# A change to a kernel

A Trainium2 kernel in Tile for eight cores. Each change is traced through the code before it is run; then its result is given, and at the end why.

## The inputs

From the reference program:

~~~python
D_MODEL = 1024
BATCH = 1
SEQ = 256
DEPTH = 2
GRID_W = 64
CTX_LEN = 256
N_HEADS = 8
N_KV_HEADS = 2
HEAD_DIM = 64
GROUP = N_HEADS // N_KV_HEADS
WINDOW = 128
BLOCK = 128
ROPE_BASE = 10000.0
ROPE_FREQS = HEAD_DIM // 4
CONF_W = 256
CONF_K = 31
SC_W = 256
SC_K = 3
FN_W = 256
FN_GROUPS = 4
FN_GROUP_W = FN_W // FN_GROUPS
N_BRANCH = 4
Q_W = N_HEADS * HEAD_DIM
KV_W = N_KV_HEADS * HEAD_DIM
IN_SIZES = (Q_W, KV_W, KV_W, 2 * CONF_W, SC_W, SC_W, SC_W, FN_W, N_BRANCH * D_MODEL)
IN_W = Q_W + 2 * KV_W + 2 * CONF_W + 3 * SC_W + FN_W + N_BRANCH * D_MODEL
D_FF = 2816
FFN_K = 3
EPS = 1e-6
NEG_INF = -1e30
kernel_name = "hybrid_parallel_mixer_dit_block"
_drawn_inputs = setup_float32
def setup_float32(seed: int = 0) -> dict:
    key = jax.random.key(0)
    ks = jax.random.split(key, 25)
    D = D_MODEL
    def nrm(k, shape, s):
        return jax.random.normal(k, shape, jnp.float32) * s
    return {
        "x": nrm(ks[0], (BATCH, SEQ, D), 1.0),
        "c": nrm(ks[1], (BATCH, D), 1.0),
        "ctx": nrm(ks[2], (BATCH, CTX_LEN, D), 1.0),
        "c_ctx": nrm(ks[3], (D,), 1.0),
        "w_ada": nrm(ks[4], (DEPTH, D, 6 * D), 0.5 * D ** -0.5),
        "b_ada": nrm(ks[5], (DEPTH, 6 * D), 0.02),
        "g_mix": 1.0 + nrm(ks[6], (DEPTH, D), 0.02),
        "w_in": nrm(ks[7], (DEPTH, D, IN_W), D ** -0.5),
        "attn_sink": nrm(ks[8], (DEPTH, N_HEADS), 1.0),
        "conf_dw_w": nrm(ks[9], (DEPTH, CONF_K, CONF_W), CONF_K ** -0.5),
        "conf_dw_b": nrm(ks[10], (DEPTH, CONF_W), 0.02),
        "conf_ln_g": 1.0 + nrm(ks[11], (DEPTH, CONF_W), 0.02),
        "conf_ln_b": nrm(ks[12], (DEPTH, CONF_W), 0.02),
        "sc_w": nrm(ks[13], (DEPTH, SC_K, SC_W), SC_K ** -0.5),
        "w_br_attn": nrm(ks[14], (DEPTH, Q_W, D), Q_W ** -0.5),
        "w_br_conf": nrm(ks[15], (DEPTH, CONF_W, D), CONF_W ** -0.5),
        "w_br_sconv": nrm(ks[16], (DEPTH, SC_W, D), SC_W ** -0.5),
        "w_br_fourier": nrm(ks[17], (DEPTH, FN_W, D), FN_W ** -0.5),
        "w_out": nrm(ks[18], (DEPTH, D, D), D ** -0.5),
        "g_ffn": 1.0 + nrm(ks[19], (DEPTH, D), 0.02),
        "w_up": nrm(ks[20], (DEPTH, D, 2 * D_FF), D ** -0.5),
        "ffn_dw_w": nrm(ks[21], (DEPTH, FFN_K, D_FF), FFN_K ** -0.5),
        "ffn_dw_b": nrm(ks[22], (DEPTH, D_FF), 0.02),
        "w_down": nrm(ks[23], (DEPTH, D_FF, D), D_FF ** -0.5),
        "g_final": 1.0 + nrm(ks[24], (D,), 0.02),
    }
def setup_float32(seed=0):
    import zlib
    import numpy as np
    out = dict(_drawn_inputs(seed))
    spreads = {}
    factors = {'ctx': 3.307,
     'g_mix': 4.827,
     'attn_sink': 8.0,
     'conf_dw_b': 64.0,
     'conf_ln_g': 200.0,
     'conf_ln_b': 200.0,
     'g_ffn': 20.199,
     'ffn_dw_b': 29.533,
     'g_final': 23.077}
    for name, (base, spread) in spreads.items():
        noise = np.random.default_rng([zlib.crc32(name.encode()), seed]).standard_normal(out[name].shape)
        drawn = base * np.exp(spread * noise) if base else spread * noise
        out[name] = __import__('jax').numpy.asarray(drawn.astype(out[name].dtype))
    for name, factor in factors.items():
        out[name] = (out[name] * factor).astype(out[name].dtype)
    return out
def setup_inputs():
    return {k: jnp.asarray(v).astype(jnp.bfloat16) for k, v in setup_float32(0).items()}
~~~

## The kernel

This version passes the check below. Parts that the changes do not touch are left out, as marked.

~~~python
import numpy as np
import ml_dtypes
from concourse import mybir
import concourse.bass as bass
bf = mybir.dt.bfloat16
f32 = mybir.dt.float32
i32 = mybir.dt.int32
AF = mybir.ActivationFunctionType
ALU = mybir.AluOpType
AX = mybir.AxisListType
E8 = ("core_a", "core_b", "hbm")
G = [list(range(8))]
EPS = 1e-6
C, X = 0, 1
def input_shard_spec():
    return {
        "c": (None, E8),
        "c_ctx": (E8,),
        "w_ada": (None, E8, None),
        "conf_dw_w": (None, None, E8),
        "conf_dw_b": (None, E8),
        "sc_w": (None, None, E8),
# ... lines 23 to 26 left out
        "w_br_conf": (None, None, E8),
        "w_br_sconv": (None, None, E8),
        "w_br_fourier": (None, None, E8),
        "w_out": (None, None, E8),
        "w_down": (None, E8, None),
    }
def const_tables():
    p = np.arange(128)
    ident = np.eye(128)
    perm = np.zeros((128, 128))
    for m in range(128):
        if m % 32 < 16:
            perm[m + 16, m] = -1.0
        else:
            perm[m - 16, m] = 1.0
    q, k = p[:, None], p[None, :]
    mask0 = np.where(k <= q, 0.0, -1e30)
    mask1 = np.where(k >= q, 0.0, -1e30)
    rep = (p[:, None] % 32 == np.arange(32)[None, :]).astype(float)
    t = np.arange(256)
    inv = 10000.0 ** (-np.arange(16) / 16.0)
    d = p % 64
    pos = np.where((d // 32 == 0)[:, None], (t // 64)[None, :], (t % 64)[None, :])
    ang = pos * inv[d % 16][:, None]
    s = np.arange(256)
    tok = 2 * np.pi * ((s[:, None] * s[None, :]) % 256) / 256.0
    ct = (np.cos(tok) / 16.0).reshape(2, 128, 256).transpose(1, 0, 2).reshape(128, 512)
    st = (np.sin(tok) / 16.0).reshape(2, 128, 256).transpose(1, 0, 2).reshape(128, 512)
    shared = np.concatenate(
        [ident, perm, mask0, mask1, rep, np.cos(ang), np.sin(ang), ct, st], axis=1
    )
    c = np.arange(64)
    per = np.zeros((8, 128, 72))
    for r in range(8):
        per[r, :, r] = 1.0
        a = 2 * np.pi * ((c[:, None] * (32 * (r % 2) + np.arange(32))[None, :]) % 64) / 64.0
        per[r, 0:64, 8:40] = np.cos(a) / 8.0
        per[r, 0:64, 40:72] = -np.sin(a) / 8.0
    return shared.astype(ml_dtypes.bfloat16), per.astype(ml_dtypes.bfloat16)
def kernel(tc, ins, outs):
    nc = tc.nc
    V, S, PE, GP, SP = nc.vector, nc.scalar, nc.tensor, nc.gpsimd, nc.sync
    sh_np, per_np = const_tables()
    sh_dram = nc.inline_tensor(sh_np, name="shared_consts")
    per_dram = nc.inline_tensor(per_np.reshape(8 * 128, 72), name="per_core_consts")
    pid = SP.partition_id()
    from contextlib import ExitStack
    with ExitStack() as es:
        W = es.enter_context(tc.sbuf_pool(name="weights", bufs=1))
        A = es.enter_context(tc.sbuf_pool(name="acts", bufs=1))
        T2 = es.enter_context(tc.sbuf_pool(name="temps", bufs=2))
        PS = es.enter_context(tc.psum_pool(name="psmm", bufs=4))
        PQ = es.enter_context(tc.psum_pool(name="pssm", bufs=4))
        uid = [0]
        def nm(base):
            uid[0] += 1
            return f"{base}{uid[0]}"
        def wt(shape, dt=bf, base="w", tag=None):
            n = nm(base)
            return W.tile(shape, dt, name=n, tag=tag if tag is not None else n)
        BUFS = {"h": 4, "yrc": 2, "yrs": 2, "yrf": 2, "yra": 2, "gate": 4, "ex8": 5, "pd": 1,
                "sr": 3, "us": 2, "ysc": 2, "yfn": 2, "ya": 2, "vt": 3, "qT": 2, "kT": 3, "m": 2, "gd": 2,
                "xsnd": 2, "msnd": 2, "ssnd": 2, "yconf": 2, "rb": 2, "s2": 2, "rs": 3}
        def at(shape, dt=bf, base="a"):
            n = nm(base)
            if base in BUFS:
                return A.tile(shape, dt, name=n, tag=base, bufs=BUFS[base])
            return A.tile(shape, dt, name=n, tag=n)
        ONE = ("mg1", "mg2", "mg12", "cxc", "csq", "dg", "gl", "xsq")
        def tt_(shape, dt, tag):
            return T2.tile(shape, dt, name=nm(tag), tag=tag, bufs=1 if tag in ONE else 2)
        def psum():
            return PS.tile([128, 512], f32, name=nm("ps"), tag="mm")
        def psq():
            return PQ.tile([128, 512], f32, name=nm("pq"), tag="sm")
        hist = []
        flow = {"depth": 0, "after": None}
        def load(out, in_):
            d = SP.dma_start(out=out, in_=in_)
            dep = mybir.DependencyInfo(mybir.DependencyClass.Sync, mybir.DependencyReason.DATA)
            if flow["depth"] and len(hist) >= flow["depth"]:
                tc.add_manual_dep(d.ins, hist[-flow["depth"]].ins.name, dep, reason="load window")
            if flow["after"] is not None:
                tc.add_manual_dep(d.ins, flow["after"].ins.name, dep, reason="load start")
                flow["after"] = None
            hist.append(d)
            return d
        def loada(out, in_):
            return S.dma_start(out=out, in_=in_)
        ccol = wt([128, 2])
        load(ccol[:, 0:1], ins["c"].rearrange("o p -> p o"))
        loada(ccol[:, 1:2], ins["c_ctx"].rearrange("(p o) -> p o", o=1))
        xt = [at([128, 2, 1024], bf, "h") for _ in range(2)]
        xo = [at([128, 2, 128], bf, "xo") for _ in range(2)]
        src = [ins["ctx"][0], ins["x"][0]]
        cst = wt([128, 2080])
        ident = cst[:, 0:128]
        ada0 = wt([128, 2048], tag="big2")
        loada(ada0[:], ins["w_ada"][0][:, 0:2048])
        load(cst[:, 0:128], sh_dram[:, 0:128])
        loada(xt[X][:], src[X].rearrange("(t p) d -> p t d", p=128))
        loada(xt[C][:], src[C].rearrange("(t p) d -> p t d", p=128))
        perm = cst[:, 128:256]
        masks = [cst[:, 256:384], cst[:, 384:512]]
        rep = cst[:, 512:544]
        cosr = cst[:, 544:800]
        sinr = cst[:, 800:1056]
        ct = cst[:, 1056:1568].rearrange("p (k t) -> p k t", k=2)
        st = cst[:, 1568:2080].rearrange("p (k t) -> p k t", k=2)
        rows_b = wt([96, 128])
        load(rows_b[:], ins["b_ada"].rearrange("l (i p) -> (l i) p", p=128))
        rows_g = wt([16, 128])
        rows_a = wt([24, 128])
        load(rows_g[:], ins["g_mix"].rearrange("l (k p) -> (l k) p", p=128))
        Win, Wgt, Wbr, Wo, Wup, Wdn = ([None, None] for _ in range(6))
        def load_in(l):
            w = ins["w_in"][l].rearrange("(k p) c -> p k c", p=128)
            Win[l] = wt([128, 8, 416], tag="Win")
            r32, r64 = pid * 32, pid * 64
            for o, n, off in (
                (0, 32, r32 + 1024), (32, 32, r32 + 768),
                (224, 64, r64), (288, 64, (pid // 4) * 64 + 512), (352, 64, (pid // 4) * 64 + 640),
                (96, 32, r32 + 1536), (64, 32, r32 + 1280),
                (192, 32, r32 + 1792), (128, 64, (pid // 2) * 64 + 2048),
            ):
                load(Win[l][:, :, o : o + n], w[:, :, bass.ds(off, n)])
                if l == 0 and o == 352:
                    load_small()
        def load_gt(l):
            w = ins["w_in"][l].rearrange("(k p) c -> p k c", p=128)
            Wgt[l] = wt([128, 8, 4, 128], tag="big0" if l else None)
            for i in (2, 3, 0, 1):
                for k in (0, 4):
                    load(Wgt[l][:, k : k + 4, i, :], w[:, k : k + 4, bass.ds(pid * 128 + 2304 + 1024 * i, 128)])
        rows_c = wt([16, 4, 32])
        rows_d = wt([8, 32])
        lnc = wt([128, 2, 2, 2])
        sinkb = wt([128, 2])
        per = wt([128, 72])
        rows_e = wt([8, 352])
        def load_small():
            for l in range(2):
                cw = ins["conf_dw_w"][l]
                load(rows_c[8 * l : 8 * l + 8, 0:3, :], cw[0:24].rearrange("(j i) c -> i j c", i=8))
                load(rows_c[8 * l : 8 * l + 7, 3, :], cw[24:31])
            load(rows_d[0:2, :], ins["conf_dw_b"][:, :])
            load(rows_d[2:8, :], ins["sc_w"].rearrange("l k c -> (l k) c"))
            load(sinkb[:], ins["attn_sink"].rearrange("l o -> (l o)").partition_broadcast(128))
            load(cst[:, 128:], sh_dram[:, 128:])
            load(per[:], per_dram[bass.ds(pid * 128, 128), :])
        def load_br(l):
            Wbr[l] = wt([128, 10, 128])
            Wo[l] = wt([128, 8, 128])
            load(Wbr[l][:, 4:6, :], ins["w_br_conf"][l].rearrange("(q h) c -> q h c", h=2))
            load(Wbr[l][:, 6:8, :], ins["w_br_sconv"][l].rearrange("(q h) c -> q h c", h=2))
            load(Wbr[l][:, 8:10, :], ins["w_br_fourier"][l].rearrange("(q h) c -> q h c", h=2))
            load(Wbr[l][:, 0:4, :], ins["w_br_attn"][l].rearrange("(q h) c -> q h c", h=4))
            load(Wo[l][:], ins["w_out"][l].rearrange("(k p) c -> p k c", p=128))
        def load_ffn(l):
            Wup[l] = wt([128, 8, 2, 352], tag="big1" if l else None)
            Wdn[l] = wt([128, 3, 1024], tag="big2" if l else None)
            w = ins["w_up"][l].rearrange("(k p) c -> p k c", p=128)
            for k in range(0, 8, 2):
                for v in range(2):
                    load(Wup[l][:, k : k + 2, v, :], w[:, k : k + 2, bass.ds(pid * 352 + 2816 * v, 352)])
            for j in range(3):
                n = 128 if j < 2 else 96
                load(Wdn[l][0:n, j, :], ins["w_down"][l][128 * j : 128 * j + n, :])
        V.memset(rows_c[:], 0.0)
        adar = [wt([128, 4096], tag="big0"), wt([128, 6144], tag="big1")]
        load_in(0)
        for s in (C, X):
            load(xo[s][:], src[s].rearrange("(t p) d -> p t d", p=128)[:, :, bass.ds(pid * 128, 128)])
        flow["depth"] = 3
        load_gt(0)
        for i in range(4):
            load(adar[0][:, 1024 * i : 1024 * i + 1024], ins["w_ada"][0][:, 2048 + 1024 * i : 3072 + 1024 * i])
        load(rows_a[0:16, :], ins["g_ffn"].rearrange("l (k p) -> (l k) p", p=128))
        load(rows_a[16:24, :], ins["g_final"].rearrange("(k p) -> k p", p=128))
        for i, nme in enumerate(("conf_ln_g", "conf_ln_b")):
            load(lnc[:, i, :, :], ins[nme].rearrange("l (q h) -> q l h", h=2))
        load(rows_e[0:6, :], ins["ffn_dw_w"].rearrange("l k c -> (l k) c"))
        load(rows_e[6:8, :], ins["ffn_dw_b"][:, :])
        load_br(0)
        load_ffn(0)
        flow["depth"] = 2
        for i in range(6):
            load(adar[1][:, 1024 * i : 1024 * i + 1024], ins["w_ada"][1][:, 1024 * i : 1024 * i + 1024])
        glu = [at([128, 264], bf, "glu") for _ in range(2)]
        cxb = [at([32, 258], bf, "cxb") for _ in range(2)]
        abf = [at([128, 3, 2, 258], bf, "abf") for _ in range(2)]
        stdz = [at([128, 2, 2], bf, "stdz") for _ in range(2)]
        for s in (C, X):
            V.memset(glu[s][:], 0.0)
            V.memset(cxb[s][:], 0.0)
            V.memset(abf[s][:], 0.0)
            V.memset(stdz[s][:], 0.0)
        ones = wt([128, 128])
        V.memset(ones[:], 1.0)
        onesf = wt([128, 128], f32)
        V.memset(onesf[:], 1.0)
        ones256 = wt([128, 128])
        V.memset(ones256[:], 1.0 / 256)
        ones256 = ones256[:]
# ... lines 231 to 247 left out
        def bcast_diag(y):
            dg = tt_([128, 2, 128], f32, "dg")
            for t in range(2):
                V.tensor_scalar(dg[:, t, :], identf[:], y[:, t : t + 1], None, ALU.mult)
            return dg
        def bcast_mm(dg):
            pb = psq()
            PE.matmul(pb[:, 0:256], lhsT=onesf[:], rhs=dg[:].rearrange("p t q -> p (t q)"), start=True, stop=True)
            return pb[:, 0:256]
        def exchange(stream, sends):
            with tc.collective(
                replica_groups=G, shared_outs=[d for d, _, _ in sends], sems=len(sends), stream=stream
            ) as cc:
                incs = []
                for (d, sr, kw), sem in zip(sends, cc.sems):
                    incs.append(cc.remote_dma_broadcast_einops(d, sr, remote_sem=sem, **kw))
                for (d, sr, kw), sem, inc in zip(sends, cc.sems, incs):
                    cc.wait_inc(sem, inc, acquire=[d])
        AG = dict(repeat="R p f -> S p R f")
        def AGP(h):
            return dict(repeat="R (p h) f -> S (R p) h f", sizes={"h": h})
        ET = mybir.EngineType
        es.enter_context(tc.manual_schedule(engines={ET.PE, ET.DVE, ET.Activation, ET.Pool}))
        th = tt_([128, 2], f32, "sil")
        S.activation(th[:], ccol[:], AF.Tanh, scale=0.5)
        hc_ = tt_([128, 2], f32, "silh")
        V.tensor_scalar(hc_[:], ccol[:], 0.5, None, ALU.mult)
        silc = wt([128, 2])
        V.scalar_tensor_tensor(silc[:], th[:], 1.0, hc_[:], ALU.add, ALU.mult)
        m0 = psq()
        for j in range(16):
            PE.matmul(m0[:, 2 * j : 2 * j + 2], lhsT=ada0[:, 128 * j : 128 * j + 128], rhs=silc[:], start=True, stop=True)
        m0s = at([128, 32], f32)
        V.tensor_copy(m0s[:], m0[:, 0:32])
# ... lines 282 to 291 left out
        for s in (X, C):
            ssq = tt_([128, 2], f32, "ssq")
            j0 = at([128, 1024], bf, "ex8")
            S.activation(j0[:], xt[s][:, 0, :], AF.Square, accum_out=ssq[:, 0:1])
            j1 = at([128, 1024], bf, "ex8")
            if s == X:
                V.scalar_tensor_tensor(j1[:], xt[s][:, 1, :], 1.0, xt[s][:, 1, :], ALU.mult, ALU.mult, accum_out=ssq[:, 1:2])
            else:
                S.activation(j1[:], xt[s][:, 1, :], AF.Square, accum_out=ssq[:, 1:2])
            _, y_ = rsqrt_cols(ssq[:], 2, 1.0 / 1024)
            dg0 = tt_([128, 2, 128], bf, "dg0")
            for t in range(2):
                V.tensor_scalar(dg0[:, t, :], ident, y_[:, t : t + 1], None, ALU.mult)
            for k2 in range(4):
                p = psum() if s == X else psq()
                pts_[s].append(p)
                for kk in range(2):
                    for t in range(2):
                        PE.matmul(
                            p[:, 256 * kk + 128 * t : 256 * kk + 128 * t + 128],
                            lhsT=xt[s][:, t, 128 * (2 * k2 + kk) : 128 * (2 * k2 + kk) + 128],
                            rhs=dg0[:, t, :], start=True, stop=True,
                        )
            if s == X:
                PE.matmul(colp[:, 0:96], lhsT=rows_b[:, :], rhs=ident[0:96, 0:96], start=True, stop=True)
                V.tensor_copy(bada[:], colp[:, 0:96])
                PE.matmul(colp[:, 96:112], lhsT=rows_g[:], rhs=ident[0:16, 0:16], start=True, stop=True)
                V.tensor_copy(gmixc[:], colp[:, 96:112])
        gmix = lambda l: gmixc[:, 8 * l : 8 * l + 8]
        m0f = wt([128, 32], f32)
        V.tensor_reduce(m0f[:], m0r[:].rearrange("p r j -> p j r"), AX.X, ALU.add)
        m0v = m0f[:].rearrange("p (i s) -> p s i", s=2)
        Amix = [[None, None], [None, None]]
        Bmix = [[None, None], [None, None]]
        Affn = [[None, None], [None, None]]
        gt1 = [[None, None], [None, None]]
        gt2 = [[None, None], [None, None]]
        Bb_mix, Bb_ffn = [None, None], [None, None]
        for s in (X, C):
            si = 1 - s
            b_ = wt([128, 8], f32)
            V.tensor_tensor(b_[:], m0v[:, si, 0:8], bada[:, 0:8], ALU.add)
            a_ = wt([128, 8], f32)
            V.scalar_tensor_tensor(a_[:], m0v[:, si, 8:16], 1.0, bada[:, 8:16], ALU.add, ALU.add)
            V.tensor_tensor(a_[:], a_[:], gmix(0), ALU.mult)
            Amix[0][s], Bmix[0][s] = a_, b_
        for s in (X, C):
            for k in range(8):
                p = pts_[s][k // 2][:, 256 * (k % 2) : 256 * (k % 2) + 256]
                a_, b_ = Amix[0][s][:, k : k + 1], Bmix[0][s][:, k : k + 1]
                if k % 2 == 0:
                    V.tensor_scalar(hT[0][s][:, k, :], p, a_, b_, ALU.mult, ALU.add)
                else:
                    S.activation(hT[0][s][:, k, :], p, AF.Identity, scale=a_, bias=b_)
        def load_xm(s):
            p = psq()
            for t in range(2):
                PE.matmul(p[:, 128 * t : 128 * t + 128], lhsT=xo[s][:, t, :], rhs=ident, start=True, stop=True)
            S.copy(xm[s][:], p[:, 0:256])
        cvc = wt([128, 16], f32)
        cdg = [wt([128, 8, 32]) for _ in range(2)]
        cdc = wt([32, 8], f32)
        sdg = wt([32, 6, 32])
        sinkf = wt([128, 2], f32)
        nsink = wt([128, 2], f32)
        onehot = per[:, 0:8]
        w2 = per[0:64, 8:72]
        def mk_cdg(l):
            V.tensor_tensor(
                cdg[l][:], rep.unsqueeze(1).broadcast_to([128, 8, 32]),
                cvc[:, 8 * l : 8 * l + 8].unsqueeze(2).broadcast_to([128, 8, 32]), ALU.mult,
            )
        def conv_params():
            cvp = psq()
            PE.matmul(cvp[:, 0:16], lhsT=rows_c[:].rearrange("i j c -> i (j c)"), rhs=ident[0:16, 0:16], start=True, stop=True)
            V.tensor_scalar(cvc[:], cvp[:, 0:16], 0.5, None, ALU.mult)
            mk_cdg(0)
            cdp = psq()
            PE.matmul(cdp[0:32, 0:8], lhsT=rows_d[:], rhs=ident[0:8, 0:8], start=True, stop=True)
            V.tensor_copy(cdc[:], cdp[0:32, 0:8])
            V.tensor_tensor(
                sdg[:], ident[0:32, 0:32].unsqueeze(1).broadcast_to([32, 6, 32]),
                cdc[:, 2:8].unsqueeze(2).broadcast_to([32, 6, 32]), ALU.mult,
            )
            V.tensor_copy(sinkf[:], sinkb[:])
            V.tensor_scalar(nsink[:], sinkb[:], -1.0, None, ALU.mult)
        def more_params():
            V.tensor_scalar(lnh[:], lnc[:].rearrange("p i l h -> p (i l h)"), 0.5, None, ALU.mult)
            colf = psq()
            PE.matmul(colf[:, 0:24], lhsT=rows_a[:, :], rhs=ident[0:24, 0:24], start=True, stop=True)
            V.tensor_copy(gfc24[:], colf[:, 0:24])
            ffp = psq()
            for j in range(3):
                n = 128 if j < 2 else 96
                PE.matmul(ffp[0:n, 8 * j : 8 * j + 8], lhsT=rows_e[:, 128 * j : 128 * j + n], rhs=ident[0:8, 0:8], start=True, stop=True)
            for j in range(3):
                n = 128 if j < 2 else 96
                V.tensor_scalar(ffc[0:n, j, :], ffp[0:n, 8 * j : 8 * j + 8], 0.5, None, ALU.mult)
        lnh = wt([128, 8], f32)
        gfc24 = wt([128, 24], f32)
        gffn = lambda l: gfc24[:, 8 * l : 8 * l + 8]
        gfin = gfc24[:, 16:24]
        ffc = wt([128, 3, 8], f32)
        fdg = [wt([128, 3, 3, 128]) for _ in range(2)]
        def mk_fdg(l):
            for j in range(3):
                n = 128 if j < 2 else 96
                for k in range(3):
                    V.tensor_scalar(fdg[l][0:n, j, k, 0:n], ident[0:n, 0:n], ffc[0:n, j, 3 * l + k : 3 * l + k + 1], None, ALU.mult)
        fbias = lambda l, j, n: ffc[0:n, j, 6 + l : 7 + l]
        full = wt([128, 2, 96], f32)
        def rest_mods(l):
            n, o = (32, 16) if l == 0 else (48, 48)
            mr = psq()
            for j in range(n):
                PE.matmul(mr[:, 2 * j : 2 * j + 2], lhsT=adar[l][:, 128 * j : 128 * j + 128], rhs=silc[:], start=True, stop=True)
            ms = at([128, 96], f32, "msnd")
            V.tensor_copy(ms[:, 0 : 2 * n], mr[:, 0 : 2 * n])
            mrr = at([128, 8, 2 * n], f32, "ex8")
            exchange("m", [(mrr[:], ms[:, 0 : 2 * n], AG)])
            mf = tt_([128, 96], f32, "mf")
            V.tensor_reduce(mf[:, 0 : 2 * n], mrr[:].rearrange("p r j -> p j r"), AX.X, ALU.add)
            V.tensor_tensor(
                full[:, :, o : o + n], mf[:, 0 : 2 * n].rearrange("p (i s) -> p s i", s=2),
                bada[:, o : o + n].unsqueeze(1).broadcast_to([128, 2, n]), ALU.add,
            )
            for v, dst in ((0, Bb_mix), (3, Bb_ffn)):
                if l == 0 and v == 0:
                    continue
                bb = wt([128, 8, 2])
                q = 48 * l + 8 * v
                V.tensor_copy(bb[:], full[:, :, q : q + 8].rearrange("p s k -> p k s"))
                dst[l] = bb
            for s in (C, X):
                si = 1 - s
                f = lambda v: full[:, si, 48 * l + 8 * v : 48 * l + 8 * v + 8]
                if l == 1:
                    a_ = wt([128, 8], f32)
                    V.scalar_tensor_tensor(a_[:], f(1), 1.0, gmix(1), ALU.add, ALU.mult)
                    Amix[1][s] = a_
                    if s == C:
                        continue
                a_ = wt([128, 8], f32)
                V.scalar_tensor_tensor(a_[:], f(4), 1.0, gffn(l), ALU.add, ALU.mult)
                Affn[l][s] = a_
                for v, dst, sc in ((2, gt1, 0.5), (5, gt2, 1.0)):
                    j_ = wt([128, 8], f32)
                    g_ = wt([128, 1], f32)
                    V.scalar_tensor_tensor(j_[:], f(v), sc, onehot, ALU.mult, ALU.mult, accum_out=g_[:])
                    dst[l][s] = g_
        def shift_rows(groups, bb, n):
            t = wt([2, n])
            o = 0
            for fn, wd in groups:
                p = psq()
                for k in range(8):
                    PE.matmul(p[0:2, 0:wd], lhsT=bb[:, k, :], rhs=fn(k), start=(k == 0), stop=(k == 7))
                S.copy(t[:, o : o + wd], p[0:2, 0:wd])
                o += wd
            return t
        def shift_ffn(l):
            return shift_rows([(lambda k: Wup[l][:, k, 0, :], 352), (lambda k: Wup[l][:, k, 1, :], 352)], Bb_ffn[l], 704)
        def shift_in(l):
            return shift_rows(
                [(lambda k: Win[l][:, k, :], 416), (lambda k: Wgt[l][:, k, :, :].rearrange("p g c -> p (g c)"), 512)],
                Bb_mix[l], 928,
            )
        class Late:
            pass
        def arrive(s, sr, xr, A_):
            h = at([128, 8, 256], bf, "h")
            for k in range(8):
                if k in (2, 4, 7):
                    S.activation(h[:, k, :], xr[:, k, :], AF.Identity, scale=A_[:, k : k + 1])
                else:
                    V.tensor_scalar(h[:, k, :], xr[:, k, :], A_[:, k : k + 1], None, ALU.mult)
            lt = Late()
            ssum = tt_([128, 2], f32, "ssum")
            V.tensor_reduce(ssum[:], sr[:].rearrange("p r t -> p t r"), AX.X, ALU.add)
            v, y = rsqrt_cols(ssum[:], 2, 1.0 / 1024)
            lt.y = y
            lt.dg = bcast_diag(y)
            V.tensor_tensor(stdz[s][:, :, 1 - s], v[:], y[:], ALU.mult)
            return h, lt
        def scales(s, lt):
            pb = bcast_mm(lt.dg)
            pr = psq()
            for t in range(2):
                PE.matmul(pr[0:2, 128 * t : 128 * t + 128], lhsT=stdz[s][:, t, :], rhs=ident, start=True, stop=True)
            s2 = at([2, 256], bf, "s2")
            S.copy(s2[:], pr[0:2, 0:256])
            rb = at([128, 256], f32, "rb")
            V.tensor_copy(rb[:], pb)
            lt.rb = rb
            lt.s2 = s2
        def proj(p, lhs, h, lt=None, wb=None):
            for k in range(8):
                PE.matmul(p, lhsT=lhs(k), rhs=h[:, k, :], start=(k == 0), stop=(k == 7 and lt is None))
            if lt is not None and wb is not None:
                PE.matmul(p, lhsT=wb, rhs=lt.s2[:], start=False, stop=True)
        kc_store = [None, None]
        vc_store = [None, None]
        def values(l, p, h, lt, wb):
            for t in range(2):
                o = p[:, 64 * t : 64 * t + 64]
                for k in range(8):
                    PE.matmul(o, lhsT=h[:, k, 128 * t : 128 * t + 128], rhs=Win[l][:, k, 352:416], start=(k == 0), stop=(k == 7 and lt is None))
                if lt is not None:
                    PE.matmul(o, lhsT=lt.s2[:, 128 * t : 128 * t + 128], rhs=wb[:, 352:416], start=False, stop=True)
            vt = at([128, 2, 64], bf, "vt")
            if lt is None:
                S.copy(vt[:].rearrange("p t c -> p (t c)"), p[:, 0:128])
            else:
                for t in range(2):
                    S.activation(vt[:, t, :], p[:, 64 * t : 64 * t + 64], AF.Identity, scale=lt.y[:, t : t + 1])
            return vt
        def gates(l, h, lt, wb, out):
            for a, b in ((2, 3), (0, 1)):
                p = psum()
                for i, g in enumerate((a, b)):
                    proj(p[:, 256 * i : 256 * i + 256], lambda k: Wgt[l][:, k, g, :], h, lt, wb[:, 416 + 128 * g : 544 + 128 * g] if lt else None)
                    if i == 0:
                        yield
                gt_ = at([128, 512], bf, "gate")
                if lt is None:
                    S.activation(gt_[:], p[:], AF.Tanh, scale=0.5)
                else:
                    gl = tt_([128, 512], f32, "gl")
                    V.tensor_tensor(
                        gl[:].rearrange("p (a t) -> p a t", a=2), p[:].rearrange("p (a t) -> p a t", a=2),
                        lt.rb[:].unsqueeze(1).broadcast_to([128, 2, 256]), ALU.mult,
                    )
                    S.activation(gt_[:], gl[:], AF.Tanh, scale=0.5)
                out.append(gt_)
                yield
        def local(l, s, yr, h, lt=None, wb=None):
            def late(p, n):
                if lt is None:
                    return p
                t = tt_([128, 256], f32, "lt1")
                V.tensor_tensor(t[0:n], p, lt.rb[0:n], ALU.mult)
                return t[0:n]
            def pj(d_, o, n):
                proj(d_, lambda k: Win[l][:, k, o : o + n], h, lt)
            def fin(d_, o, n):
                if lt is not None:
                    PE.matmul(d_, lhsT=wb[:, o : o + n], rhs=lt.s2[:], start=False, stop=True)
# ... lines 539 to 579 left out
            if s == C:
                kc_store[l], vc_store[l] = kT, vt
            yield
            if s == X:
                pr = psq()
# ... lines 585 to 596 left out
            exchange(f"c{s}", [(yr["conf"][:], us[:], AGP(2))])
            yield
            ya = at([64, 256], bf, "ya")
            keys = [(kc_store[l], vc_store[l], 0), (kc_store[l], vc_store[l], 1)]
# ... lines 601 to 614 left out
            for qb in range(2):
# ... lines 616 to 627 left out
                esks.append(esk)
            yield
            pf = psq()
            for t in range(2):
# ... lines 632 to 646 left out
            V.tensor_tensor(ysc[:], pc2[0:32, 0:256], bs, ALU.mult)
            yield
            n_ = 0
            for half, tab in ((0, ct), (1, st)):
# ... lines 651 to 665 left out
            S.copy(yfn[:], pf[0:32, 256:512])
            yield
            py = psq()
            for qb in range(2):
# ... lines 670 to 679 left out
            )
            yield
        def conf_norm(l, u, out):
            pm = psq()
# ... lines 684 to 689 left out
            S.activation(sq[:].rearrange("p h f -> p (h f)"), xc[:].rearrange("p h f -> p (h f)"), AF.Square)
            yield
            pv = psq()
            for t in range(2):
# ... lines 694 to 696 left out
            dg = bcast_diag(y_)
            yield
            pb = bcast_mm(dg)
            yc = at([128, 2, 256], bf, "yconf")
# ... lines 701 to 710 left out
            out.append(yc)
            yield
        def send_x(s, po, g, xr, sr):
            snd = at([128, 256], bf, "xsnd")
# ... lines 715 to 717 left out
            V.scalar_tensor_tensor(xm[s][:], po, g[:], xm[s][:], ALU.mult, ALU.add)
            yield
            pq = psq()
            for t in range(2):
# ... lines 722 to 724 left out
            exchange(s, [(xr[:], snd[:], AG), (sr[:], ss[:], AG)])
            yield
        def merge(l, s, yr, gts, xr, sr):
            ycs = []
            cn = conf_norm(l, yr["conf"], ycs)
            next(cn)
            yield
            next(cn)
            yield
            next(cn)
            z1 = psum()
            for h in range(2):
                PE.matmul(z1[:, 0:256], lhsT=Wbr[l][:, 6 + h, :], rhs=yr["sc"][:, h, :], start=(h == 0), stop=(h == 1))
            for h in range(2):
                PE.matmul(z1[:, 256:512], lhsT=Wbr[l][:, 8 + h, :], rhs=yr["fn"][:, h, :], start=(h == 0), stop=(h == 1))
            t1 = tt_([128, 512], f32, "mg1")
            V.scalar_tensor_tensor(t1[:], gts[0][:], 1.0, z1[:], ALU.add, ALU.mult)
            t12 = tt_([128, 256], f32, "mg12")
            V.tensor_tensor(t12[:], t1[:, 0:256], t1[:, 256:512], ALU.add)
            yield
            yc = ycs[0]
            z2 = psum()
            for h in range(4):
                PE.matmul(z2[:, 0:256], lhsT=Wbr[l][:, h, :], rhs=yr["attn"][:, h, :], start=(h == 0), stop=(h == 3))
            for h in range(2):
                PE.matmul(z2[:, 256:512], lhsT=Wbr[l][:, 4 + h, :], rhs=yc[:, h, :], start=(h == 0), stop=(h == 1))
            t2 = tt_([128, 512], f32, "mg2")
            V.scalar_tensor_tensor(t2[:, 0:256], gts[1][:, 0:256], 1.0, z2[:, 0:256], ALU.add, ALU.mult)
            V.tensor_tensor(t12[:], t12[:], t2[:, 0:256], ALU.add)
            V.scalar_tensor_tensor(t2[:, 256:512], gts[1][:, 256:512], 1.0, z2[:, 256:512], ALU.add, ALU.mult)
            m_ = at([128, 256], bf, "m")
            V.tensor_tensor(m_[:], t12[:], t2[:, 256:512], ALU.add)
            mr = at([128, 8, 256], bf, "ex8")
            exchange(s, [(mr[:], m_[:], AG)])
            yield
            po = psum()
            for k in range(8):
                PE.matmul(po[:, 0:256], lhsT=Wo[l][:, k, :], rhs=mr[:, k, :], start=(k == 0), stop=(k == 7))
            yield from send_x(s, po[:, 0:256], gt1[l][s], xr, sr)
        def ffn(l, s, xr_in, sr_in, wb, xr_out, sr_out):
            h, lt = arrive(s, sr_in, xr_in, Affn[l][s])
            gd = at([128, 3, 256], bf, "gd")
            ps = []
            def wcols(j):
                return 128 if j < 2 else 96
            def up(j):
                n = wcols(j)
                pair = [psum(), psum()]
                for v in range(2):
                    proj(pair[v][0:n, 0:256], lambda k: Wup[l][:, k, v, 128 * j : 128 * j + n], h, lt)
                ps.append(pair)
            def fin(j):
                n = wcols(j)
                for v in range(2):
                    p = ps[j][v][0:n, 0:256]
                    PE.matmul(p, lhsT=wb[:, 352 * v + 128 * j : 352 * v + 128 * j + n], rhs=lt.s2[:], start=False, stop=True)
                for v in range(2):
                    V.tensor_tensor(abf[s][0:n, j, v, 1:257], ps[j][v][0:n, 0:256], lt.rb[0:n], ALU.mult)
            def conv(j):
                n = 128 if j < 2 else 96
                pc = psq()
                for k in range(3):
                    PE.matmul(pc[0:n, 0:256], lhsT=fdg[l][0:n, j, k, 0:n], rhs=abf[s][0:n, j, 0, k : k + 256], start=(k == 0), stop=(k == 2))
                th = tt_([128, 256], f32, "th32")
                S.activation(th[0:n], pc[0:n, 0:256], AF.Tanh, bias=fbias(l, j, n))
                u = tt_([128, 256], f32, "v32")
                V.scalar_tensor_tensor(u[0:n], pc[0:n, 0:256], fbias(l, j, n), abf[s][0:n, j, 1, 1:257], ALU.add, ALU.mult)
                V.scalar_tensor_tensor(gd[0:n, j, :], th[0:n], 1.0, u[0:n], ALU.add, ALU.mult)
            up(0)
            up(1)
            yield
            scales(s, lt)
            fin(0)
            fin(1)
            up(2)
            conv(0)
            yield
            fin(2)
            conv(1)
            yield
            conv(2)
            yield
            pd = at([128, 8, 256], bf, "pd")
            for s2 in range(4):
                p = psum()
                for ss in range(2):
                    for j in range(3):
                        n = 128 if j < 2 else 96
                        S_ = 2 * s2 + ss
                        PE.matmul(
                            p[:, 256 * ss : 256 * ss + 256], lhsT=Wdn[l][0:n, j, 128 * S_ : 128 * S_ + 128],
                            rhs=gd[0:n, j, :], start=(j == 0), stop=(j == 2),
                        )
                dst = pd[:, 2 * s2 : 2 * s2 + 2, :].rearrange("p a f -> p (a f)")
                if s2 % 2 == 0:
                    V.tensor_copy(dst, p[:])
                else:
                    S.copy(dst, p[:])
            rc = at([128, 8, 256], bf, "ex8")
            exchange(s, [(rc[:], pd[:], dict(rearrange="R p S f -> S p R f"))])
            yield
            po = psum()
            for k in range(8):
                PE.matmul(po[:, 0:256], lhsT=ident, rhs=rc[:, k, :], start=(k == 0), stop=(k == 7))
            yield from send_x(s, po[:, 0:256], gt2[l][s], xr_out, sr_out)
        def ctx_kv(r2c, wb):
            hC, ltC = arrive(C, r2c[1], r2c[0], Amix[1][C])
            p = psum()
            proj(p[0:64, 0:256], lambda k: Win[1][:, k, 288:352], hC, ltC)
            yield
            scales(C, ltC)
            PE.matmul(p[0:64, 0:256], lhsT=wb[:, 288:352], rhs=ltC.s2[:], start=False, stop=True)
            kc1 = at([64, 256], bf, "kT")
            V.tensor_tensor(kc1[:], p[0:64, 0:256], ltC.rb[0:64], ALU.mult)
            vc1 = values(1, psum(), hC, ltC, wb)
            kc_store[1], vc_store[1] = kc1, vc1
            yield
        def mk_yr():
            return {
                "conf": at([128, 2, 256], bf, "yrc"),
                "sc": at([128, 2, 256], bf, "yrs"),
                "fn": at([128, 2, 256], bf, "yrf"),
                "attn": at([128, 4, 256], bf, "yra"),
            }
        mx_ = lambda: (at([128, 8, 256], bf, "ex8"), at([128, 8, 2], f32, "sr"))
        def go(*gens):
            for g in gens:
                next(g, None)
        yrs = [mk_yr() for _ in range(2)]
        g0 = [[], []]
        lX = local(0, X, yrs[X], hT[0][X])
        lC = local(0, C, yrs[C], hT[0][C])
        gX = gates(0, hT[0][X], None, None, g0[X])
        gC = gates(0, hT[0][C], None, None, g0[C])
        go(lX)
        conv_params()
        go(lC, lX, lC, lX, gX, lC, lX, gX, lX, lC, lX, lC, gX, lC, gX)
        more_params()
        load_xm(X)
        load_xm(C)
        rX, rC = mx_(), mx_()
        mX = merge(0, X, yrs[X], g0[X], *rX)
        mC = merge(0, C, yrs[C], g0[C], *rC)
        go(mX, gC, mX, gC)
        mk_fdg(0)
        go(mX, gC, mX)
        rest_mods(0)
        go(gC, mC, mX, mC)
        load_in(1)
        load_gt(1)
        go(mX, mC)
        wbf0 = shift_ffn(0)
        go(mC)
        rest_mods(1)
        load_ffn(1)
        load_br(1)
        qX, qC = mx_(), mx_()
        fX = ffn(0, X, rX[0], rX[1], wbf0, *qX)
        go(mC, fX, mC, fX, fX, fX, fX)
        fC = ffn(0, C, rC[0], rC[1], wbf0, *qC)
        go(fC, fC, fX, fC, fX, fC)
        mk_fdg(1)
        mk_cdg(1)
        wbi1 = shift_in(1)
        go(fC)
        hX, ltX = arrive(X, qX[1], qX[0], Amix[1][X])
        yr1 = mk_yr()
        g1 = []
        lX = local(1, X, yr1, hX, ltX, wbi1)
        gX = gates(1, hX, ltX, wbi1, g1)
        go(lX, fC, lX, fC)
        wbf1 = shift_ffn(1)
        kv = ctx_kv(qC, wbi1)
        go(gX, kv, gX, kv, lX, gX, lX, gX, lX, lX)
        r3 = mx_()
        r4 = mx_()
        mX = merge(1, X, yr1, g1, *r3)
        go(mX, mX, mX, mX, mX, mX)
        fX = ffn(1, X, r3[0], r3[1], wbf1, *r4)
        go(fX, fX, fX, fX, fX)
        gfd = wt([128, 8, 128])
        for k in range(8):
            V.tensor_scalar(gfd[:, k, :], ident, gfin[:, k : k + 1], None, ALU.mult)
        go(fX, fX)
        ssum = tt_([128, 2], f32, "ssum")
        ot = at([128, 2, 1024], bf, "h")
        ps = []
        for t in range(2):
            for hf in range(2):
                p = psum()
                for kk in range(4):
                    k = 4 * hf + kk
                    PE.matmul(p[:, 128 * kk : 128 * kk + 128], lhsT=r4[0][:, k, 128 * t : 128 * t + 128], rhs=gfd[:, k, :], start=True, stop=True)
                ps.append(p)
        V.tensor_reduce(ssum[:], r4[1][:].rearrange("p r t -> p t r"), AX.X, ALU.add)
        _, y_ = rsqrt_cols(ssum[:], 2, 1.0 / 1024)
        for t in range(2):
            for hf in range(2):
                dst = ot[:, t, 512 * hf : 512 * hf + 512]
                if hf == 0:
                    V.tensor_scalar(dst, ps[2 * t + hf][:], y_[:, t : t + 1], None, ALU.mult)
                else:
                    S.activation(dst, ps[2 * t + hf][:], AF.Identity, scale=y_[:, t : t + 1])
            SP.dma_start(out=outs[0][0, 128 * t : 128 * t + 128, :], in_=ot[:, t, :])
~~~

## The check

Each version is built for the chip and then run in the instruction-level simulator with its race detector on. The run must end, and the outputs must be finite and agree with the reference within bounds. A version can fail by a data race, a semaphore race, a deadlock, NaN or inf, wrong values, a read of memory that it has not written, or a refusal by the build. The simulator fills memory that was never written with NaN and refuses most reads of bytes that still belong to an earlier tile. Tile gives a tile its slot at its first write; tiles of one tag take their slots in the order in which the code first writes them, while other ready work may be reordered; a deadlock over slots is found when the kernel is built.

## Change 1, to the kernel above

~~~diff
--- before.py
+++ after.py
@@ -114,18 +114,23 @@
         def loada(out, in_):
             return S.dma_start(out=out, in_=in_)
         ccol = wt([128, 2])
-        load(ccol[:, 0:1], ins["c"].rearrange("o p -> p o"))
-        loada(ccol[:, 1:2], ins["c_ctx"].rearrange("(p o) -> p o", o=1))
         xt = [at([128, 2, 1024], bf, "h") for _ in range(2)]
         xo = [at([128, 2, 128], bf, "xo") for _ in range(2)]
         src = [ins["ctx"][0], ins["x"][0]]
         cst = wt([128, 2080])
         ident = cst[:, 0:128]
         ada0 = wt([128, 2048], tag="big2")
-        loada(ada0[:], ins["w_ada"][0][:, 0:2048])
+        rows_b = wt([96, 128])
+        rows_g = wt([16, 128])
+        rows_a = wt([24, 128])
+        loada(xt[X][:], src[X].rearrange("(t p) d -> p t d", p=128))
+        load(ccol[:, 0:1], ins["c"].rearrange("o p -> p o"))
+        load(ccol[:, 1:2], ins["c_ctx"].rearrange("(p o) -> p o", o=1))
+        load(ada0[:], ins["w_ada"][0][:, 0:2048])
         load(cst[:, 0:128], sh_dram[:, 0:128])
-        loada(xt[X][:], src[X].rearrange("(t p) d -> p t d", p=128))
-        loada(xt[C][:], src[C].rearrange("(t p) d -> p t d", p=128))
+        load(rows_b[:], ins["b_ada"].rearrange("l (i p) -> (l i) p", p=128))
+        load(rows_g[:], ins["g_mix"].rearrange("l (k p) -> (l k) p", p=128))
+        load(xt[C][:], src[C].rearrange("(t p) d -> p t d", p=128))
         perm = cst[:, 128:256]
         masks = [cst[:, 256:384], cst[:, 384:512]]
         rep = cst[:, 512:544]
@@ -133,11 +138,6 @@
         sinr = cst[:, 800:1056]
         ct = cst[:, 1056:1568].rearrange("p (k t) -> p k t", k=2)
         st = cst[:, 1568:2080].rearrange("p (k t) -> p k t", k=2)
-        rows_b = wt([96, 128])
-        load(rows_b[:], ins["b_ada"].rearrange("l (i p) -> (l i) p", p=128))
-        rows_g = wt([16, 128])
-        rows_a = wt([24, 128])
-        load(rows_g[:], ins["g_mix"].rearrange("l (k p) -> (l k) p", p=128))
         Win, Wgt, Wbr, Wo, Wup, Wdn = ([None, None] for _ in range(6))
         def load_in(l):
             w = ins["w_in"][l].rearrange("(k p) c -> p k c", p=128)
@@ -409,6 +409,7 @@
             V.tensor_copy(ms[:, 0 : 2 * n], mr[:, 0 : 2 * n])
             mrr = at([128, 8, 2 * n], f32, "ex8")
             exchange("m", [(mrr[:], ms[:, 0 : 2 * n], AG)])
+            yield
             mf = tt_([128, 96], f32, "mf")
             V.tensor_reduce(mf[:, 0 : 2 * n], mrr[:].rearrange("p r j -> p j r"), AX.X, ALU.add)
             V.tensor_tensor(
@@ -439,6 +440,7 @@
                     g_ = wt([128, 1], f32)
                     V.scalar_tensor_tensor(j_[:], f(v), sc, onehot, ALU.mult, ALU.mult, accum_out=g_[:])
                     dst[l][s] = g_
+            yield
         def shift_rows(groups, bb, n):
             t = wt([2, n])
             o = 0
@@ -856,34 +858,36 @@
         lC = local(0, C, yrs[C], hT[0][C])
         gX = gates(0, hT[0][X], None, None, g0[X])
         gC = gates(0, hT[0][C], None, None, g0[C])
-        go(lX)
-        conv_params()
-        go(lC, lX, lC, lX, gX, lC, lX, gX, lX, lC, lX, lC, gX, lC, gX)
-        more_params()
-        load_xm(X)
-        load_xm(C)
         rX, rC = mx_(), mx_()
         mX = merge(0, X, yrs[X], g0[X], *rX)
         mC = merge(0, C, yrs[C], g0[C], *rC)
-        go(mX, gC, mX, gC)
+        go(lX)
+        conv_params()
+        go(lC, lX, gX, lX, gX, lC, lX)
+        more_params()
+        go(lX, gX, lX)
+        load_xm(X)
+        md = rest_mods(0)
+        go(md, mX, lC, mX, lC, gX)
+        go(mX, lC, mX, lC)
         mk_fdg(0)
-        go(mX, gC, mX)
-        rest_mods(0)
-        go(gC, mC, mX, mC)
+        go(md)
+        wbf0 = shift_ffn(0)
+        go(gC, mX)
+        flow["after"] = None
         load_in(1)
         load_gt(1)
-        go(mX, mC)
-        wbf0 = shift_ffn(0)
-        go(mC)
-        rest_mods(1)
+        load_xm(C)
+        go(gC, mX, mC, gC, mC, gC)
+        qX, qC = mx_(), mx_()
+        fX = ffn(0, X, rX[0], rX[1], wbf0, *qX)
+        md = rest_mods(1)
+        go(md, mC, fX, mC, fX, fX, mC, fX)
         load_ffn(1)
         load_br(1)
-        qX, qC = mx_(), mx_()
-        fX = ffn(0, X, rX[0], rX[1], wbf0, *qX)
-        go(mC, fX, mC, fX, fX, fX, fX)
+        go(mC, fX, md)
         fC = ffn(0, C, rC[0], rC[1], wbf0, *qC)
         go(fC, fC, fX, fC, fX, fC)
-        mk_fdg(1)
         mk_cdg(1)
         wbi1 = shift_in(1)
         go(fC)
@@ -893,9 +897,11 @@
         lX = local(1, X, yr1, hX, ltX, wbi1)
         gX = gates(1, hX, ltX, wbi1, g1)
         go(lX, fC, lX, fC)
+        mk_fdg(1)
+        kv = ctx_kv(qC, wbi1)
+        go(gX, gX, kv, kv, lX, gX, lX, gX, lX)
         wbf1 = shift_ffn(1)
-        kv = ctx_kv(qC, wbi1)
-        go(gX, kv, gX, kv, lX, gX, lX, gX, lX, lX)
+        go(lX)
         r3 = mx_()
         r4 = mx_()
         mX = merge(1, X, yr1, g1, *r3)
~~~

### Trace

1. The diff, hunk by hunk.
   - Hunk 1: the `xt[X]` load goes first on the ACT queue. `ccol` column 1, `ada0` and `xt[C]` move from `loada` to `load` (SP). `rows_b` and `rows_g` load earlier. Shapes and tags are unchanged.
   - Hunk 2: the old `rows_*` lines are removed from their former place.
   - Hunks 3 and 4: `rest_mods` becomes a generator with a yield after its `"m"` exchange and one at the end. `mrr` (tag `ex8`, 5 slots) may now live longer.
   - Hunk 5: the layer 0 issue order is rewritten. It affects tags `mm` (4 PSUM slots), `sm` (4), `ex8`, the single-slot temps, `big0` to `big2`, and the Python lists `gt1`, `Affn`, `Bb_ffn`, `Bb_mix`.
   - Hunk 6: `ctx_kv` and `shift_ffn(1)` move within layer 1, and `mk_fdg(1)`, removed in hunk 5, is added there.

2. Hunks 1 and 2. Does any load lose its tile or its order? Every `wt` is created before its load, and `src`, `ident` and `cst` precede their uses. `flow["depth"]` is 0 there, so no window dependency is added. Both columns of `ccol` are still written, by separate DMAs, before `S.activation(th[:], ccol[:], ...)`, and Tile tracks those writes. `ada0` is still the first tile of `big2`. The step closes.

3. The generator form. Every call must now be advanced. `md = rest_mods(0)` is advanced by `go(md, mX, ...)` and `go(md)`. `rest_mods(1)` is advanced by `go(md, mC, ...)` and `go(mC, fX, md)`. Two advances reach the last yield in each case. `gffn(l)` needs `gfc24`, which `more_params()` writes earlier. Closed.

4. Are the Python values ready when read? `merge` counts as follows: steps 1 and 2 are `conf_norm` parts, 3 is `z1`, 4 is `z2` and its exchange, 5 is `po` and the start of `send_x`, 6 is the second exchange.
   - mX[3] needs `gts[0]` (gX[2], done); mX[4] needs `gts[1]` (gX[4], done just before `go(mX, lC, mX, lC)`).
   - mX[5] needs `gt1[0][X]`, set by the second `go(md)`; it runs afterwards in `go(gC, mX)`.
   - `shift_ffn(0)` needs `Bb_ffn[0]` and fX[1] needs `Affn[0][X]`; both follow that `go(md)`.
   - `shift_in(1)` needs `Bb_mix[1]`, set by the md advance in `go(mC, fX, md)`.
   - lX[3] reads `kc_store[0]`, set by lC[1], which runs first.
   
   Closed.

5. `local` prints six yields; the left-out lines may hold others, but the old schedule advances each `local` six times. The new one advances lX by 1, then 3, then 2, so six; lC gets 2, then 2, then 2, so six. gX gets 2, 1, 1 and gC gets 1, 3, so four each. Layer 1 lX gets 2, then 3, then 1. Closed.

6. Weight tags. `Wgt[1]` takes `big0` after `adar[0]`; md(0) part 1 holds its readers and comes earlier. `load_ffn(1)` takes `big1` after md(1) part 1 has read `adar[1]`, and `big2` after the early `m0` matmuls. Each release precedes in program order. Closed.

7. `ex8`, five slots. Around layer 0's end the first writes are: `mrr` at md(1)[1], `mr` of C at mC[4], `rX[0]` earlier, `rC[0]` at mC[6], `rc` of X at fX[5]. `rX[0]` is released by `arrive` in fX[1], so at most four of these are live together when `rc` is written. `mrr` is released by the md advance right after fX[5], ahead of fX[6]'s `qX`. Closed.

8. Single-slot temps. `mg12` lives from `merge` step 3 to step 4; no second `merge` runs step 3 between. `dg` made in mC[2] is read in mC[3], before fX[1] makes another; the one from fX[1] is read in fX[2], and mC[4] makes none. The bodies left out of `conf_norm` are not needed for this. Closed.

9. PSUM tag `mm`, four slots: can any interval hold all four across a yield? `ffn` step 1 runs `up(0)` and `up(1)`, each with `pair = [psum(), psum()]`, which is four tiles. They are read only in step 2, where `fin(j)` first adds `PE.matmul(p, lhsT=wb[...], rhs=lt.s2[:], start=False, stop=True)` and then runs `V.tensor_tensor(abf[s][0:n, j, v, 1:257], ps[j][v][0:n, 0:256], ...)`. So between fX[1] and fX[2] every `mm` slot is occupied. Which code is issued there?

10. Old order: mC had four advances before `go(mC, fX, mC, fX, ...)`: two in `go(gC, mC, mX, mC)`, one in `go(mX, mC)`, one in `go(mC)`. So mC[5] (`po`) preceded fX[1], and mC[6] sat between fX[1] and fX[2]. mC[6] prints `pq = psq()`, which is tag `sm`. No `psum()` fell in the interval. `fC` was advanced as `go(fC, fC, ...)`, with nothing between.

11. New order: `go(gC, mX, mC, gC, mC, gC)` gives mC[1] and mC[2]. Then `go(md, mC, fX, mC, fX, fX, mC, fX)` gives md[1], mC[3], fX[1], mC[4], fX[2]. mC[3] takes `z1`, whose reader `V.scalar_tensor_tensor(t1[:], ..., z1[:], ...)` is in the same step, so its slot frees before fX[1] needs it. fX[1] then fills four slots. mC[4] runs `z2 = psum()` and first writes it with `PE.matmul(z2[:, 0:256], ...)`. That is a fifth live `mm` tile.

12. Can the scheduler escape by running `fin` first? `tc.manual_schedule(engines={ET.PE, ET.DVE, ET.Activation, ET.Pool})` is in force from before the first matmul, and the PE and DVE streams are therefore taken to stay in code order. In PE order, `z2`'s matmul precedes `fin(0)`'s. In DVE order, the reads of `z2` precede the `abf` writes that release the pairs. `z2` waits for a slot; the slot waits for `fin(0)`'s matmul and vector read; both stand behind `z2` on their engines. Two `mm` tiles cannot share a slot while live, and all four slots hold unfinished accumulations (`stop` is withheld since `lt` is not None). The cycle closes with no dependence on timing.

13. Remaining places. fX[3], fX[4] and mC[5] use `psq` or one `psum` after `up(2)`; `po` is a third live tile, so it fits. gC is finished before fX[1]. In hunk 6, `ctx_kv` holds one `psum` across its yield, and the preceding `go(gX, gX, kv, kv)` finishes the gate pair first. `mk_fdg(1)` needs only `ffc`. No fault there.

14. Weighing. The only fault found is the fifth `mm` tile between fX[1] and fX[2], and it is certain if the named engines keep code order. Data values and initialisation otherwise hold. The forecast is a deadlock over PSUM slots, found when the kernel is built; the remaining doubt is whether the manual schedule could move `fin` ahead of `z2`.

Verdict before the run: it deadlocks (chance of passing: 6 in 100).

### Result

The version deadlocked.

~~~text
concourse.bass_interp.DeadlockException: Deadlock detected!
Tile ps285_1270 (needed by I-1271, InstMatmult from kernel.py::750) is waiting for a slot of tag 'mm' of pool 'psmm' (bufs=4); all of that tag's slots are held by ps281_1234, ps282_1235, ps283_1252, ps284_1253.
If the tiles on a line above must be live at the same time, raise bufs= for their tag or give some of them another tag.
Core 0, ins I-1272, InstMatmult from kernel.py::750 deadlocked waiting for instruction I-1271, InstMatmult from kernel.py::750 to start in instruction I-1272
Core 0, ins I-1273, InstMatmult from kernel.py::750 deadlocked waiting for instruction I-1272, InstMatmult from kernel.py::750 to start in instruction I-1273
Core 0, ins I-1275, InstMatmult from kernel.py::752 deadlocked waiting for instruction I-1274, InstMatmult from kernel.py::750 to start in instruction I-1275
Core 0, ins I-1276, InstMatmult from kernel.py::752 deadlocked waiting for instruction I-1274, InstMatmult from kernel.py::750 to start in instruction I-1276
Core 0, ins I-1276, InstMatmult from kernel.py::752 deadlocked waiting for instruction I-1275, InstMatmult from kernel.py::752 to start in instruction I-1276
Core 0, ins I-1278, InstTensorScalarPtr from kernel.py::754 deadlocked waiting for instruction I-1274, InstMatmult from kernel.py::750 to complete in instruction I-1278
Core 0, ins I-1278, InstTensorScalarPtr from kernel.py::754 deadlocked waiting for instruction I-1276, InstMatmult from kernel.py::752 to complete in instruction I-1278
Core 0, ins I-1279, InstTensorTensor from kernel.py::755 deadlocked waiting for instruction I-1278, InstTensorScalarPtr from kernel.py::754 to complete in instruction I-1279
Core 0, ins I-1280, InstTensorScalarPtr from kernel.py::756 deadlocked waiting for instruc
~~~

## Trying a fix

Steps 9 to 12 found this fault. `ps285_1270`, refused at I-1271 (`kernel.py::750`), is `z2` of mC[4]; the holders `ps281_1234`, `ps282_1235`, `ps283_1252` and `ps284_1253` are the two pairs of fX[1]. A repair must issue fX[2], with `fin(0)` and `fin(1)`, before mC[4].

~~~diff
--- before.py
+++ after.py
@@ -883,5 +883,5 @@
         fX = ffn(0, X, rX[0], rX[1], wbf0, *qX)
         md = rest_mods(1)
-        go(md, mC, fX, mC, fX, fX, mC, fX)
+        go(md, mC, fX, fX, mC, fX, mC, fX)
         load_ffn(1)
         load_br(1)
~~~

fX[2] now drains four `mm` tiles before mC[4], and `up(2)` leaves two live, so `z2` is the third. fX[3] drains those before `po` in mC[5]. `mg12` still spans only mC[3] to mC[4], and at most three of the five `ex8` slots are counted when `rc` of X is written. All advance totals stay. The remaining risk is a second fault later in the rewritten schedule, perhaps over `sm` tiles in left-out lines of `local`; the patch itself adds little. Chance of passing: 85 in 100.

The patched version passed the check.

The run confirms that the reordered line clears the refusal and that the check finds no second fault; the patched version was not run on a chip. The patch cures the fault. It gives up only the issue of mC[4], with its exchange, between fX[1] and fX[2]. "A repair must issue fX[2]" before mC[4] is too strong: mC[4] issued before fX[1] would also keep `z2` out of the interval.

## Why change 1 failed

Tiles that are live together in one tag may not exceed its `bufs`; the rule follows from `bufs=4` for `psmm` and from the message. With the engines under `tc.manual_schedule`, a tile's write cannot wait for a slot that only later code on the same engine frees.

Before the change, mC[6] was the only advance between fX[1] and fX[2], and its only printed PSUM tile is `psq()`, tag `sm`.

On a chip. The build stops while the instructions are being ordered, so no program exists and nothing reaches a chip.

The trace in hindsight. Steps 9 to 12 decided it and hold.

False, without effect:
- Step 7, "fX[6]'s `qX`": `qX` is written by the exchange in the second part of `send_x`, the seventh advance of `fX`.
- Step 13, "`po` is a third live tile": the third advance of `fX` has already run `fin(2)`, so at the fifth advance of `mC` `po` is the only live `mm` tile.
- Step 13, "needs only `ffc`": `mk_fdg` reads `ident` too.

Step 4 (for lX[3]) assumes no `yield` in the left-out part of `local`. The doubt of step 14, whether `fin` could overtake `z2`, is settled by the message. The patched version passed, so the change held no second fault that the check finds.

To carry over. When generators that share a tag are interleaved anew under a fixed engine order, count for each yield the tiles still unread across it, and check that whatever is now issued there fits in the remaining `bufs`.
